# A change to a kernel

A Trainium2 kernel in raw Bass. Each change is traced through the code before it is run; then its result is given, and at the end why.

## The inputs

From the reference program:

~~~python
D_MODEL = 2048
BATCH = 1
SEQ = 256
DEPTH = 2
HEAD_DIM = 128
N_HEADS_A = D_MODEL // HEAD_DIM
N_KV_A = 4
ROT_DIM = HEAD_DIM // 4
IDX_HEADS = 16
IDX_DIM = 64
IDX_ROT = IDX_DIM // 4
TOPK_MAX = 256
N_HEADS_B = D_MODEL // HEAD_DIM
N_KV_B = 4
BLOCK_Q = 128
PLE_DIM = 256
ROPE_THETA = 500000.0
LN_EPS = 1e-5
N_A_LAYERS = DEPTH // 2
N_B_LAYERS = DEPTH - N_A_LAYERS
ALPHA = (2.0 * DEPTH) ** 0.25
BETA = (8.0 * DEPTH) ** -0.25
WIDTH_A = N_HEADS_A * HEAD_DIM
KVW_A = N_KV_A * HEAD_DIM
SPLITS_A = tuple(int(c) for c in np.cumsum([WIDTH_A, KVW_A, KVW_A, WIDTH_A, IDX_HEADS * IDX_DIM, IDX_DIM]))
COLS_A = WIDTH_A + 2 * KVW_A + WIDTH_A + IDX_HEADS * IDX_DIM + IDX_DIM + IDX_HEADS
WIDTH_B = N_HEADS_B * HEAD_DIM
KVW_B = N_KV_B * HEAD_DIM
DEPTH_2 = 1
MIX_WIDTH = D_MODEL
MLA_WIDTH = D_MODEL // 2
HGRN_WIDTH = MIX_WIDTH - MLA_WIDTH
MLA_HEADS = 8
MLA_V_DIM = MLA_WIDTH // MLA_HEADS
MLA_NOPE_DIM = 128
MLA_ROPE_DIM = 64
MLA_Q_RANK = D_MODEL // 4
N_MOD = 6
def setup_inputs(seed=0):
    out = dict(first_inputs(seed))
    for name, value in second_inputs(seed + 1).items():
        if name != "x":
            out[name + "_2"] = value
    return out
def setup_inputs(seed=0):
    import zlib
    import numpy as np
    out = dict(_drawn_inputs(seed))
    spreads = {}
    factors = {'b_mod_2': 3.718,
     'post_mix_g_2': 4.153,
     'pre_mlp_g_2': 4.052,
     'post_mlp_g_2': 4.531,
     'q_norm_g_2': 8.0,
     'kv_norm_g_2': 8.0,
     'hgrn_norm_g_2': 18.612,
     'hgrn_lb_logits_fwd_2': 4.75,
     'hgrn_lb_logits_bwd_2': 4.359}
    for name, (base, spread) in spreads.items():
        noise = np.random.default_rng([zlib.crc32(name.encode()), seed]).standard_normal(out[name].shape)
        drawn = base * np.exp(spread * noise) if base else spread * noise
        out[name] = __import__('jax').numpy.asarray(drawn.astype(out[name].dtype))
    for name, factor in factors.items():
        out[name] = (out[name] * factor).astype(out[name].dtype)
    return out
~~~

## The kernel

This version passes the check below. Parts that the changes do not touch are left out, as marked.

~~~python
from collections import defaultdict, namedtuple
from contextlib import ExitStack
import concourse.bass as bass
from concourse import mybir
F32 = mybir.dt.float32
F32R = mybir.dt.float32r
I32 = mybir.dt.int32
U8 = mybir.dt.uint8
ACT = mybir.ActivationFunctionType
ALU = mybir.AluOpType
AXX = mybir.AxisListType.X
P = 128
RB = 2
T = RB * P
D = 2048
KT = D // P
# ... lines 17 to 19 left out
GROUP = NH // NKV
# ... lines 21 to 25 left out
LN_EPS, RMS_EPS = 1e-5, 1e-6
NEG = -1e30
# ... lines 28 to 41 left out
ROUNDS = N_SEL // 8
MLA_STD_SLOT = 36
# ... lines 44 to 50 stand in the diff
    ("b_kvq", 6, (0, 3, 3, 3, 2, 2), 4, 512), ("b_gate", 4, (2, 2, 2, 2), 4, 512), ("b_out", 4, (0, 2, 2, 2), 4, 512),
    ("ple1", 4, (0, 2, 2, 2), 4, 512),
    ("c_f", 4, (0, 3, 3, 3), 4, 512), ("c_hq", 2, (3, 3), 4, 512), ("c_hi", 2, (0, 0), 4, 512), ("c_mla", 2, (0, 0), 4, 416),
# ... lines 54 to 56 left out
THREE_RAW = ("c_hi", "c_mla", "c_hg", "uq", "ukv")
BY_ROWS = ("c_hi", "c_mla", "c_hg")
# ... lines 59 to 65 stand in the diff
def plan():
    out, v, g, s, m = {}, 0, 0, 0, 0
    for n, (name, units, mods, kq, width) in enumerate(STAGES):
        nxt = STAGES[n + 1][0] if n + 1 < len(STAGES) else None
        q0, t0 = [], []
# ... lines 71 to 80 left out
PLAN = plan()
def raw_plan():
    at, slots, counts, before = 0, [], [], []
    last, n = [-1] * 4, [0] * 4
    for st in PLAN.values():
        places = range(3 if st.name in THREE_RAW else 4)
        for _ in range(4 * st.units + sum(st.mods)):
# ... lines 88 to 91 left out
            before.append(last[k])
            last[k] = at
# ... lines 94 to 105 stand in the diff
    for st in PLAN.values():
        for u in range(st.units):
# ... lines 108 to 114 left out
def quarter_at(st, u, j):
    return st.q0[u] + j + LEAD[st.mods[u]][j]
# ... lines 117 to 130 left out
class Lane:
# ... lines 132 to 134 left out
    def at(self, key="step"):
        return self.base.get(key, 0) + self.n[key]
    def did(self, ins):
        ins.then_inc(self.step, 1)
        self.n["step"] += 1
    def sync(self):
        self.eng.wait_ge(self.step, self.at())
    def link(self, ins):
        self.did(ins)
        self.sync()
    def loop(self, count, per, body, first=0):
# ... lines 146 to 176 left out
def crossed(x, half, flip=False):
    (plane, _), d = x.ap[1], 0
# ... lines 179 to 181 left out
def build(nc, d, out):
    ctx = ExitStack()
    with ctx:
# ... lines 185 to 187 left out
        def _(eng):
            sync_program(nc, eng, m, d, out)
        @block.gpsimd
        def _(eng):
            pool_program(nc, eng, m, d)
        @block.scalar
        def _(eng):
            scalar_program(nc, eng, m, d)
        @block.vector
        def _(eng):
            vector_program(nc, eng, m, d)
        @block.tensor
        def _(eng):
            tensor_program(nc, eng, m, d)
def memory(nc, ctx, d, out):
    m = Names()
    def sb(name, shape, dt=F32):
        return ctx.enter_context(nc.sbuf_tensor(name, shape, dt))
    def ps(name, shape):
        return ctx.enter_context(nc.psum_tensor(name, shape, F32))
    def sem(name):
        return ctx.enter_context(nc.semaphore(name))
    arena = nc.alloc_sbuf_tensor("arena", [P, WORDS], F32)
    base = nc.lookup_mloc(arena).addr
    def at(name, word, shape, dt=F32):
        n = 1
        for x in shape[1:]:
            n *= x
        assert word + (n // 4 if dt == U8 else n) <= WORDS, (name, word + n)
        return nc.alloc_sbuf_tensor_at(name, shape, dt, offset=base + 4 * word)
# ... lines 218 to 228 left out
    m.spare = [[at(f"w_{part}_spare_{n}", word, [P, 2048], F32R) for part, word in zip(("high", "low"), words)] for n, words in enumerate(SPARE_SLOTS)]
    m.xh, m.xl = sb("x_high", [P, KT, T], F32R), sb("x_low", [P, KT, T], F32R)
    m.const = sb("const", [P, NCONST])
    m.ident, m.ones = m.const[:, C_IDENT:C_IDENT + P], m.const[:, C_ONES:C_ONES + P]
    m.tri, m.late, m.ge = (m.const[:, c:c + P] for c in (C_TRI, C_LATE, C_GE))
    m.cond = sb("cond_row", [P, D])
    m.modc = sb("mod_columns", [P, MOD_TILES])
    m.modr = sb("mod_rows", [64, P])
# ... lines 237 to 239 left out
    m.cs = sb("cos_sin", [P, 2, RB, NROT])
    m.st = sb("stats", [P, RB, 4, 6])
    m.mv = sb("mean_var", [P, 2 * RB, 2])
# ... lines 243 to 248 stand in the diff
    m.posf = at("positions_f", 4104, [P, 2 * RB])
    m.ang = at("angles", 4112, [P, RB, NROT])
# ... lines 251 to 319 left out
    m.h_md = at("h_spans", 18432, [P, 2, 9, P], F32R)
    m.h_mask = at("h_level_masks", 22784, [P, LEVELS - 1, P], U8)
# ... lines 322 to 329 stand in the diff
    m.ur = at("u_rows", 16384, [P, 2, RB, 512])
    m.z_pg = at_raw("z_row_post", 2048 * RAW_LAST[0][1], [P, D])
# ... lines 332 to 335 left out
    m.mod_d = nc.dram_tensor("mod_row", (6 * D,), F32).ap()
    m.res_d = nc.dram_tensor("residual_kept", (T, D), F32).ap()
    m.s_landed = [sem(f"quarter_landed_{j}") for j in range(4)]
    m.s_raw_used = sem("raw_used")
    m.s_w_high = sem("w_high")
    m.s_w_used = sem("w_used")
    m.s_x_high_ready = sem("x_high_ready")
    m.s_x_low_ready = sem("x_low_ready")
    m.s_y_ready = sem("y_ready")
# ... lines 345 to 350 left out
    m.s_rows2_landed = sem("rows2_landed")
    m.s_gain_rows_landed = sem("gain_rows_landed")
# ... lines 353 to 359 left out
    m.s_brow_landed = sem("brow_landed")
# ... lines 361 to 369 left out
    m.s_om_rows = sem("mix_rows_whole")
    m.s_var_ready = sem("var_ready")
# ... lines 372 to 431 left out
    m.s_m_done = sem("m_done")
# ... lines 433 to 454 left out
    m.s_h_qc = sem("h_qc")
# ... lines 456 to 461 stand in the diff
    m.s_h_mul = sem("h_mul")
# ... lines 463 to 471 left out
    m.s_g_free = [sem(f"product_free_{b}") for b in range(2)]
# ... lines 473 to 478 stand in the diff
def gemm_turns(st, turn, tail):
# ... lines 480 to 483 left out
def mod_gains(d, first):
# ... lines 485 to 491 stand in the diff
def scores(m, c):
# ... lines 493 to 497 left out
def sync_program(nc, sp, m, d, out):
    lane = Lane(sp, m.s_pe_step)
    def load_quarter(st, u, j, src):
        at = quarter_at(st, u, j)
        if RAW_BEFORE[at] >= 0:
            sp.wait_ge(m.s_raw_used, RAW_BEFORE[at] + 5)
        k = RAW_SLOT[at]
        sp.dma_start(m.raw[:, k, 0:st.kq * st.width], src).then_inc(m.s_landed[k], 16)
    def load_tile(at, src):
        sp.wait_ge(m.s_raw_used, RAW_BEFORE[at] + 5)
        k = RAW_SLOT[at]
        sp.dma_start(m.raw[:, k, :], src).then_inc(m.s_landed[k], 16)
    def load_unit(name, u, after=()):
        st = PLAN[name]
        for j in range(4):
            load_quarter(st, u, j, d.w[name][u, j])
            tile = tile_at(st, u, j)
            if tile:
                load_tile(tile[1], d.w_mod[tile[0]])
            if (u, j) in after:
                after[u, j]()
    def gemm(name, before_tail=None, next_too=True, after=()):
        st = PLAN[name]
# ... lines 521 to 530 left out
    def bring(tile, src, s):
        sp.dma_start(tile, src).then_inc(s, 16)
# ... lines 533 to 544 left out
    bring(m.h_mask[:], d.level_masks.rearrange("p (a b) -> p a b", a=LEVELS - 1), m.s_h_consts)
    with nc.allow_non_contiguous_dma(reason="128 gains"):
# ... lines 547 to 552 stand in the diff
        sp.wait_ge(m.s_a_done, NKV)
        bring(m.res[:], d.x.rearrange(tokens, p=P), m.s_x_landed)
# ... lines 555 to 578 left out
    bring(m.res_d.rearrange(tokens, p=P), m.res[:], m.s_res_stored)
    def unit_by_unit(name):
        for u in range(1 if name == "c_f" else 0, PLAN[name].units):
            load_unit(name, u)
            if name == "c_f" and u in (1, 2):
                sp.wait_ge(m.s_w_used, 4 * PLAN["c_f"].g0 + 8)
# ... lines 585 to 587 left out
            if name == "c_f" and u == 3:
                sp.wait_ge(m.s_w_used, 4 * (PLAN["c_f"].g0 + 2) + 4)
# ... lines 590 to 596 left out
    bring(m.cond[:], rows(d.c, D), m.s_cond_landed)
    unit_by_unit("c_om")
    def x_rows():
# ... lines 600 to 613 stand in the diff
    for rb in range(RB):
# ... lines 615 to 619 left out
    lane = Lane(pool, m.s_pool_step)
# ... lines 621 to 633 left out
def scalar_program(nc, act, m, d):
    lane = Lane(act, m.s_act_step)
    def high(st, u, js=range(4), aside=None):
# ... lines 637 to 644 left out
    def high_unit(name, u, js=range(4), aside=None):
        high(PLAN[name], u, js, aside)
# ... lines 647 to 649 left out
    def mod_store(part, first, last):
        act.wait_ge(m.s_mod_row, part)
        act.dma_start(m.mod_d[P * first:P * last].rearrange("(c p) -> c p", p=P), m.modr[0:last - first, :]).then_inc(m.s_mod_stored, 16)
    def mod_bias(first, last):
        act.dma_start(m.brow[0:last - first, :], d.b_mod.rearrange("(c p) -> c p", p=P)[first:last, :]).then_inc(m.s_brow_landed, 16)
        act.wait_ge(m.s_gain_ones, 1)
        for row, gain in mod_gains(d, first):
            act.dma_start(m.grow[row:row + KT, :], gain.rearrange("(c p) -> c p", p=P)).then_inc(m.s_brow_landed, 16)
    def gemm(name, take, next_too=True, late=0, aside=None):
        st = PLAN[name]
# ... lines 660 to 702 left out
    def std(first=0, last=RB):
# ... lines 704 to 706 left out
    def row_high(items, some):
        for i in some:
            rb, c = items[i]
            n = lane.n["T"]
            act.wait_ge(m.s_t_full[n % 2], n // 2 + 1)
            act.activation(m.xh[:, 4 * c:4 * c + 4, P * rb:P * rb + P], m.t[:, n % 2, :].rearrange("p (k t) -> p k t", k=4), ACT.Copy)\
               .then_inc(m.s_x_high_ready, 1)
            lane.n["T"] += 1
# ... lines 715 to 804 left out
    def rows_in(name, between=None):
# ... lines 806 to 819 left out
    high_unit("b_kvq", 0, [2])
    high_columns(4, 2)
    high_unit("b_kvq", 0, [3])
# ... lines 823 to 829 stand in the diff
            act.activation(m.b_kt[:].rearrange("p (a k) t -> p a (k t)", a=2), m.t[:], ACT.Copy).then_inc(m.s_b_k_copied, 1)
        t = b - B_DOTS_AT
        if 0 <= t < PAIRS:
            act.wait_ge(m.s_b_z, t + 1)
            for hh, bank in enumerate((m.t[:, 1], m.u[:, 1])):
# ... lines 835 to 837 left out
                act.activation(m.b_z11[:, h:h + HD], bank[:, T:384], ACT.Copy, scale=HD ** -0.5).then_inc(m.s_b_zc, 1)
        t = b - B_DOTS_AT + 1
        if 0 <= t < PAIRS:
            act.wait_ge(m.s_b_qtp, t + 1)
            act.activation(m.b_qt[:, t % 2], m.t[:, 0, :], ACT.Copy).then_inc(m.s_b_qtc, 1)
# ... lines 843 to 875 left out
        st = PLAN["ple1"]
# ... lines 877 to 940 left out
        st, done = PLAN[name], first
# ... lines 942 to 959 left out
    def ahead_of(name):
        st = PLAN[name]
        def ahead(u, j):
# ... lines 963 to 966 left out
            elif (name, j) != ("c_hg", 3):
                high_unit(st.next, 0, [j - 1])
        return ahead
    act.wait_ge(m.s_h_consts, 64)
# ... lines 971 to 977 stand in the diff
            std(0, 2 * RB)
    by_rows("c_mla", 2, m.pm, ACT.Copy, 0, heads_slot, ahead_of("c_mla"))
    by_rows("c_hg", 4, m.pg, ACT.Silu, 0, with_norm, ahead_of("c_hg"))
    for q, bank in enumerate((m.u[:, 0], m.u[:, 1], m.g[:, 3])):
        act.wait_ge(m.s_m_pmt, q + 1)
        act.activation(m.xh[:, 2 * q:2 * q + 2, :], bank.rearrange("p (k t) -> p k t", k=2), ACT.Copy).then_inc(m.s_m_pmh, 1)
# ... lines 984 to 989 left out
    act.activation(m.mq[:].rearrange("p r h e -> p (r h) e")[:, :, NOPE + ROPE:], m.ones[:, 0:ROPE].unsqueeze(1).broadcast_to((P, RB * MH, ROPE)),
                   ACT.Copy, scale=0.0).then_inc(m.s_m_pad, 1)
# ... lines 992 to 1012 left out
    def mla_slot(n):
# ... lines 1014 to 1029 left out
        if 0 <= h < MH and odd:
# ... lines 1031 to 1033 left out
            for rb in range(RB):
                act.activation(m.m_lg[:, rb], m.t[:, 1, T * rb:T * rb + T], ACT.Exp, scale=mscale, bias=m.m_nm[:, h % 2, rb:rb + 1],
                               accum_out=m.m_sum[:, h % 2, rb:rb + 1]).then_inc(m.s_m_p, 1)
    oh, om = PLAN["c_oh"], PLAN["c_om"]
    for b in range(8):
        u, j = divmod(b, 4)
        for rb in range(RB):
            mla_slot(2 * b + rb)
        if b % 2:
            k = (b // 2) % 2
            act.wait_ge(m.s_w_used, 4 * (oh.g0 + u) + 4 + j + 1)
            act.activation(m.mix[:, :, 512 * (b // 2):512 * (b // 2) + 512], m.g[:, 2 * k:2 * k + 2, :], ACT.Copy).then_inc(m.s_g_free[k], 1)
        st, v = (oh, b + 3) if b + 3 < 8 else (om, b - 5)
# ... lines 1047 to 1049 left out
    high(om, 0, [3])
    mla_slot(18)
    mla_slot(19)
# ... lines 1053 to 1077 stand in the diff
    def squares(q, k):
        act.wait_ge(m.s_w_used, 4 * (mlp.g0 + 8 * q + k) + 8)
        lane.did(act.activation(m.ur[:, k % 2], m.g[:, 2 * (k % 2):2 * (k % 2) + 2, :], ACT.Relu))
        act.wait_ge(m.s_act_step, lane.at())
        act.activation(m.ur[:, k % 2], m.ur[:, k % 2], ACT.Square).then_inc(m.s_g_free[k % 2], 1)
    def u_high(q, k):
        for half in range(2):
            b = (mlp_t0 + half) % 2
            act.wait_ge(m.s_t_full[b], (mlp_t0 + half) // 2 + 4 * q + k + 1)
            act.activation(m.uh[:, 4 * k + 2 * half:4 * k + 2 * half + 2, :], m.t[:, b, :].rearrange("p (k t) -> p k t", k=2), ACT.Copy)\
               .then_inc(m.s_x_high_ready, 1)
# ... lines 1089 to 1107 left out
    for rb in range(RB):
        std(rb, rb + 1)
def vector_program(nc, dve, m, d):
    lane = Lane(dve, m.s_dve_step)
    stt = dve.scalar_tensor_tensor
    def low(st, u, js=range(4), aside=None):
        n = st.kq * st.width
        for j in js:
            at = quarter_at(st, u, j)
            dve.wait_ge(m.s_w_high, 4 * (st.g0 + u) + j + 1)
            hi, lo = (split_tile(m, which, st, u, j, 0, n) for which in range(2))
            dve.tensor_tensor(lo, m.raw[:, RAW_SLOT[at], 0:n], hi.bitcast(F32), ALU.subtract).then_inc(m.s_raw_used, 1)
            tile = tile_at(st, u, j)
            if tile:
                mod_tile(*tile)
            if aside:
                aside(j)
    def low_unit(name, u, js=range(4), aside=None):
        low(PLAN[name], u, js, aside)
    def mod_tile(tile, at):
        dve.wait_ge(m.s_landed[RAW_SLOT[at]], 16 * RAW_COUNT[at])
        w = m.raw[:, RAW_SLOT[at], :]
# ... lines 1130 to 1140 stand in the diff
        dve.wait_ge(m.s_w_used, 4 * (st.g0 + 2 * i + k) + 8)
    def gemm(name, take=None, next_too=True, late=0, aside=None):
        st = PLAN[name]
# ... lines 1144 to 1184 left out
        st = PLAN[name]
# ... lines 1186 to 1188 left out
    def rope(x, heads, half, rates, rb, tmp, out=None):
# ... lines 1190 to 1198 left out
    def inverse_std(first=0, last=RB):
# ... lines 1200 to 1202 left out
    def row_low(items, i):
        rb, c = items[i]
        n = lane.n["T"]
        dve.wait_ge(m.s_x_high_ready, lane.n["xh"] + 1)
        k, t = slice(4 * c, 4 * c + 4), slice(P * rb, P * rb + P)
        dve.tensor_tensor(m.xl[:, k, t], m.t[:, n % 2, :].rearrange("p (k t) -> p k t", k=4), m.xh[:, k, t].bitcast(F32), ALU.subtract)\
           .then_inc(m.s_t_free[n % 2], 1)
        lane.n["T"] += 1
        lane.n["xh"] += 1
    def spread(n_chunks):
        for rb in range(RB):
# ... lines 1214 to 1219 left out
    def row_mean_square(rb):
        mean, var = m.mv[:, rb, 0:1], m.mv[:, rb, 1:2]
        lane.link(dve.tensor_tensor(m.msq[:, rb:rb + 1], mean, mean, ALU.mult))
        stt(m.msq[:, rb:rb + 1], m.msq[:, rb:rb + 1], RMS_EPS, var, ALU.add, ALU.add).then_inc(m.s_var_ready, 1)
    def chunk(c):
        return slice(512 * c, 512 * c + 512)
# ... lines 1226 to 1260 left out
    for rb in range(RB):
# ... lines 1262 to 1266 left out
    for part in (TWO_PI_HI, TWO_PI_MID, TWO_PI_LO):
# ... lines 1268 to 1275 left out
    for rb in range(RB):
# ... lines 1277 to 1310 left out
    for rb in range(RB):
# ... lines 1312 to 1317 left out
        for lg, first, last in ((lg0, 0, P), (lg1, P, 384)):
# ... lines 1319 to 1326 left out
    def head_low(bank, h):
        xl, xh = (x[:, bass.ds(h, 1), :].rearrange("p k t -> p (k t)") for x in (m.xl, m.xh))
        return dve.tensor_tensor(xl, m.t[:, bank, T:2 * T], xh.bitcast(F32), ALU.subtract)
    def group_low(c, high_ready, done):
        dve.wait_ge(high_ready, c + 1)
        xl, xh = (x[:, GROUP * c:GROUP * c + GROUP, :].rearrange("p (a k) t -> p a (k t)", a=2) for x in (m.xl, m.xh))
# ... lines 1333 to 1355 left out
    def norm_and_embed(name_out, name_ple, layer):
        def add(st, i, k):
# ... lines 1358 to 1367 left out
        gemm(name_out, add, late=2)
# ... lines 1369 to 1379 left out
        def whole(rb):
            x = m.res[:, rb, chunk(3)]
            if rb == 0:
                dve.wait_ge(m.s_first_rows, 1 + layer)
                lane.link(stt(x, x, ALPHA, m.g[:, 2, :], ALU.mult, ALU.add))
            else:
                product_done(st_out, 1, 1)
                stt(x, x, ALPHA, m.g[:, 3, :], ALU.mult, ALU.add).then_inc(m.s_g_free[1], 1)
                dve.wait_ge(m.s_g_free[1], st_out.s0 // 2 + 3)
            lane.link(dve.bn_stats(m.st[:, rb, 3, :], x))
            lane.link(dve.bn_aggr(m.mv[:, rb, :], m.st[:, rb, 0:4, :]))
            dve.tensor_scalar(m.msq[:, rb:rb + 1], m.mv[:, rb, 1:2], LN_EPS, None, ALU.add).then_inc(m.s_var_ready, 1)
            if rb == 0:
                dve.wait_ge(m.s_rows_landed, 32 * (layer + 1))
            centred(rb, 0)
            inverse_std(rb, rb + 1)
            shifted(rb, 0)
# ... lines 1397 to 1484 left out
    def normed(x, gain, shift, out, following):
        def scaled(c):
            for rb in range(RB):
                lane.did(stt(out[:, rb, chunk(c)], x[:, rb, chunk(c)], m.rstd[:, rb:rb + 1], gain[:, chunk(c)], ALU.mult, ALU.mult))
            lane.sync()
            o = out[:, :, chunk(c)]
            dve.tensor_tensor(o, o, shift[:, chunk(c)].unsqueeze(1).broadcast_to((P, RB, 512)), ALU.add).then_inc(m.s_y_ready, 1)
            lane.n["y"] += 1
# ... lines 1493 to 1526 left out
    def forget(st, i, k):
        def bound(dr):
            dve.wait_ge(m.s_h_rows, 32 * (dr + 1))
            b = m.h_l0[:, dr, 0]
            dve.tensor_tensor(b, b, m.h_l0[:, dr, 1], ALU.subtract).then_inc(m.s_h_lb, 1)
# ... lines 1532 to 1541 left out
    low_unit("c_hq", 0, [3])
    def last_forget(st, i, k):
        if k == 0:
# ... lines 1545 to 1551 stand in the diff
        lf = m.h_lf[:].rearrange("p r (a c) -> p a r c", a=2)[:, :, :, HD * h:HD * h + HD]
        for dr in range(2):
            ins = dve.tensor_tensor(m.h_lfl[:, dr], lf[:, dr], m.h_lfh[:, dr].bitcast(F32), ALU.subtract)
# ... lines 1555 to 1557 left out
    def decayed(h, group):
        dve.wait_ge(m.s_h_ex, 4 * h + 2 * group + 2)
        for l in range(4):
            half = P >> (4 * group + l)
# ... lines 1562 to 1665 left out
    for rb in range(RB):
# ... lines 1667 to 1684 left out
    for rb in range(RB):
# ... lines 1686 to 1692 left out
    def mla_slot(n):
# ... lines 1694 to 1708 left out
        if 0 <= h - 2 < MH and not odd:
# ... lines 1710 to 1715 stand in the diff
        mla_slot(2 * b)
# ... lines 1717 to 1720 left out
    def add_mix(b):
        k = b % 2
        dve.wait_ge(m.s_w_used, 4 * om.g0 + 4 + b + 1)
# ... lines 1724 to 1743 stand in the diff
    for k in range(2):
        dve.wait_ge(m.s_g_free[k], om.s0 // 2 + 1)
# ... lines 1746 to 1748 left out
    mla_slot(19)
# ... lines 1750 to 1823 stand in the diff
    def hidden_low(q, k):
        for half in range(2):
            b = (t0 + half) % 2
            dve.wait_ge(m.s_x_high_ready, x0 + 8 * q + 2 * k + half + 1)
            s = slice(4 * k + 2 * half, 4 * k + 2 * half + 2)
            dve.tensor_tensor(m.ul[:, s, :], m.t[:, b, :].rearrange("p (k t) -> p k t", k=2), m.uh[:, s, :].bitcast(F32), ALU.subtract)\
               .then_inc(m.s_t_free[b], 1)
    def hidden_quarter(q, last):
        for k in range(8):
# ... lines 1833 to 1842 left out
            if k < 7 or not last:
# ... lines 1844 to 1850 stand in the diff
                    return
                dve.wait_ge(m.s_w_used, 4 * (mlp.g0 + 8 * q + k) + 8)
# ... lines 1853 to 1856 left out
                if last:
                    dve.wait_ge(m.s_g_free[k % 2], mlp.s0 // 2 + 4 * q + k // 2 + 2)
# ... lines 1859 to 1865 left out
    for rb in range(RB):
# ... lines 1867 to 1880 left out
def tensor_program(nc, pe, m, d):
    lane = Lane(pe, m.s_pe_step)
    def quarter(st, u, j, pair, x0, first, last, xh=m.xh, xl=m.xl, middle=None):
# ... lines 1884 to 1895 left out
    def half(st, u, j, bank, rb, x0, first, last, between=None, xh=m.xh, xl=m.xl):
        for kk in range(st.kq):
            if between and kk in between:
                between[kk]()
            hi, lo = (split_tile(m, which, st, u, j, st.width * kk, st.width * kk + st.width) for which in range(2))
            for n, (x, w) in enumerate(((xh, hi), (xh, lo), (xl, hi))):
                ins = pe.matmul(bank[:, 0:st.width], x[:, x0 + kk, P * rb:P * rb + P], w,
                                start=first and kk == 0 and n == 0, stop=last and kk == st.kq - 1 and n == 2)
        return ins
    def unit(st, u, half_s, pair, xh=m.xh, xl=m.xl, aside=None):
# ... lines 1906 to 1911 left out
        def last(st, u, half_s, pair, aside, xh=m.xh, xl=m.xl):
# ... lines 1913 to 1926 left out
    def gemm(name, after=None, first=None, aside=None, last=None):
        st = PLAN[name]
        def pair(i, first=None):
# ... lines 1930 to 1940 left out
    def mod_turn(first, last):
        n = last - first
        pe.transpose(m.u[0:n, 0, 0:P], m.modc[:, first:last], m.ident).then_inc(m.s_mod_turned, 1)
# ... lines 1944 to 1949 left out
        for kt in range(2):
# ... lines 1951 to 1988 left out
    def rows_arriving(x, items, turns, first=(0, 2), kept_rows=False):
        n, y = None, None
        def turn(i):
            rb, c = items[i]
            pe.wait_ge(m.s_y_ready, y + i + 1)
            b = bank_for_columns()
            for kt in range(4):
                ins = pe.transpose(m.t[:, b, P * kt:P * kt + P], x[:, rb, 512 * c + P * kt:512 * c + P * kt + P], m.ident)
            ins.then_inc(m.s_t_full[b], 1)
        def begin():
            nonlocal n, y
            n, y = lane.n["T"], lane.n["y"]
            turn(0)
        def go(st):
            if n is None:
                begin()
            if not kept_rows:
                pe.wait_ge(m.s_g_free[0], st.s0 // 2 + 1)
            for i, (rb, c) in enumerate(items):
                if kept_rows and (rb, c) == (1, 0):
                    pe.wait_ge(m.s_g_free[0], st.s0 // 2 + 1)
                pe.wait_ge(m.s_t_free[(n + i) % 2], (n + i) // 2 + 2)
                pe.wait_ge(m.s_raw_used, quarter_at(st, 0, c) + 5)
                between = {at: (lambda: turn(nth)) for at, nth in [turns[i]]} if i in turns else None
                ins = half(st, 0, c, m.g[:, rb], rb, 4 * c, c == 0, c == 3, between)
                if (1 - rb, c) in items[:i]:
                    ins.then_inc(m.s_w_used, 1)
            lane.n["y"] += len(items)
        return {first[0]: begin, first[1]: lambda: turn(1)}, go
# ... lines 2018 to 2089 left out
        for n, (lg, first) in enumerate(((lg0, 0), (lg1, 0), (lg1, P))):
# ... lines 2091 to 2135 left out
    def norm_and_embed(name_out, name_ple, layer, first, last=None):
        between, go = rows_arriving(m.res, ROWS_THREE, TURNS_AHEAD)
# ... lines 2138 to 2183 left out
    def later_sums(c):
        pe.wait_ge(m.s_b_spr, 2 * c + 2)
        first, second = m.b_sp[c], m.b_sp2[c]
# ... lines 2187 to 2214 left out
    between, go = rows_arriving(m.c_h, ROWS_THREE, TURNS_AHEAD_C, (1, 3))
    norm_and_embed("b_out", "ple1", 1, groups_arriving(m.s_b_done, lambda: b_columns(3)), row_by_row(between, 3))
    gemm("c_f", None, go)
# ... lines 2218 to 2224 stand in the diff
    pe.wait_ge(m.s_g_free[0], (hq.s0 + hq.units) // 2 + 1)
    def spans(h, group, dr, banks):
# ... lines 2227 to 2308 left out
        st = PLAN[name]
# ... lines 2310 to 2327 left out
        for kt in range(2):
# ... lines 2329 to 2332 left out
    for rb in range(RB):
# ... lines 2334 to 2342 left out
    for st, x0 in ((uq, 0), (ukv, 4)):
# ... lines 2344 to 2403 left out
    oh, om = PLAN["c_oh"], PLAN["c_om"]
    for b in range(8):
        u, j = divmod(b, 4)
        k = (b // 2) % 2
        if b % 2 == 0:
            pe.wait_ge(m.s_g_free[k], (oh.s0 + b // 2) // 2 + 1)
        pe.wait_ge(m.s_raw_used, quarter_at(oh, u, j) + 5)
        for rb in range(RB):
            ins = half(oh, u, j, m.g[:, 2 * k + rb], rb, 8 + 4 * (b % 2), b % 2 == 0, b % 2 == 1)
            if rb:
# ... lines 2414 to 2439 stand in the diff
        for half in range(2):
            b = (t0 + half) % 2
            pe.wait_ge(m.s_t_free[b], (t0 + half) // 2 + 4 * q + k + 1)
            blocks(b, lambda kt, rb: m.ur[:, k % 2, rb, T * half + P * kt:T * half + P * kt + P])
    def hidden_quarter(q, first=None, last=False):
        for k in range(8):
# ... lines 2446 to 2448 left out
            elif k == 4:
                pe.wait_ge(m.s_g_free[0], mlp.s0 // 2 + 4 * q + 3)
                for j in range(4):
                    if j == 2:
                        hidden_columns(q, 3)
                    for half in range(2):
                        pe.wait_ge(m.s_t_free[(t0 + half) % 2], (t0 + half) // 2 + 4 * q + j + 2)
# ... lines 2456 to 2466 left out
def shape_constants():
# ... lines 2468 to 2474 stand in the diff
    tau, spans = s, np.zeros((P, 2, 9, P))
# ... lines 2476 to 2479 left out
    def level(l):
        half = P >> l
# ... lines 2482 to 2491 left out
def packed(inputs):
# ... lines 2493 to 2517 left out
    out["x_t"] = x.T.reshape(KT, P, T).transpose(1, 0, 2)
# ... lines 2519 to 2525 stand in the diff
def program(nc, arrays):
    import numpy as np
# ... lines 2528 to 2534 left out
    d.positions = a["positions"]
    d.positions_2 = a["positions_2"]
    d.w = {name: a[f"w_{name}"] for name in PLAN}
    d.ln_g = a["ln_g"]
    d.ln_b = a["ln_b"]
# ... lines 2540 to 2542 left out
    d.w_mod = a["w_mod"].rearrange("(n p) k -> n p k", p=P)
# ... lines 2544 to 2550 stand in the diff
    d.hgrn_g = a["hgrn_norm_g_2"][0]
# ... lines 2552 to 2568 left out
~~~

## The check

Each version is built for the chip and then run in the instruction-level simulator with its race detector on. The run must end, and the outputs must be finite and agree with the reference within bounds. A version can fail by a data race, a semaphore race, a deadlock, NaN or inf, wrong values, a read of memory that it has not written, or a refusal by the build. The simulator fills memory that was never written with NaN and refuses most reads of bytes that still belong to an earlier tile.

## Change 1, to the kernel above

~~~diff
--- before.py
+++ after.py
@@ -44,7 +44,7 @@
 MLA_FIRST_SLOT = 1
 C_IDENT, C_ONES, C_TRI, C_LATE, C_GE, C_ROT = 0, 128, 256, 384, 512, 640
 C_PLUS = C_ROT
-NCONST = C_PLUS + 2
+NCONST = C_PLUS + 1
 STAGES = [
     ("a_idx", 4, (0, 0, 0, 0), 4, 276), ("a_qkv", 6, (2, 2, 2, 2, 2, 2), 4, 512), ("a_gate", 4, (2, 2, 2, 2), 4, 512),
     ("a_out", 4, (0, 2, 2, 2), 4, 512), ("ple0", 4, (0, 2, 2, 2), 4, 512),
@@ -59,7 +59,7 @@
 PRODUCTS = {"uq": 4, "ukv": 4, "c_oh": 4, "c_om": 8}
 LEAD = {0: (0, 0, 0, 0, 0), 2: (0, 0, 1, 1, 2), 3: (0, 0, 1, 2, 3)}
 MOD_TILES = 6 * D // P
-MODS_FIRST, MODS_MIXER, MODS_LAST = 32, 80, 96
+MODS_FIRST, MODS_GATE, MODS_MIXER, MODS_LAST = 32, 48, 80, 96
 Stage = namedtuple("Stage", "name units mods kq width q0 t0 g0 s0 next")
 class Names:
     pass
@@ -94,12 +94,14 @@
             at += 1
     return slots, counts, before, sorted((last[k], k) for k in range(4))
 RAW_SLOT, RAW_COUNT, RAW_BEFORE, RAW_LAST = raw_plan()
-SPARE_SLOTS = ((18432, 20480), (13312, 15360), (8192, 6144))
+SPARE_SLOTS = ((18432, 20480), (13312, 15360), (8192, 6144), (8192, 14336), (12288, 16384))
 def slots_for(name, u, j):
     out = name in ("a_out", "b_out") and (u, j) >= (0, 3)
-    spare = (out or name in ("ple0", "b_kvq", "ple1") or (name == "c_f" and u < 2),
+    mixer_end = (name == "c_om" and (u, j) >= (1, 1)) or (name == "mlp" and u == 0)
+    spare = (out or name in ("ple0", "b_kvq", "ple1", "c_om") or (name == "c_f" and u < 2) or mixer_end,
              out or (name in ("ple0", "ple1") and u == 0),
-             name == "c_f" and (0, 1) <= (u, j) < (2, 0))
+             name == "c_f" and (0, 1) <= (u, j) < (2, 0),
+             mixer_end, mixer_end)
     return [k for k in range(RING)] + [RING + n for n, free in enumerate(spare) if free]
 def ring_plan():
     slots, before, last = [], [], [-1] * (RING + len(SPARE_SLOTS))
@@ -243,6 +245,8 @@
     m.rstd = sb("rstd", [P, 2 * RB])
     m.msq = sb("mean_square", [P, 2 * RB])
     m.x_sq = sb("x_square_sums", [P, RB, 4])
+    m.m_sq = sb("mix_square_sums", [P, RB, 4])
+    m.mcol = sb("mlp_norm_columns", [P, 3 * KT])
     m.dummy = sb("credit_word", [P, 1])
     m.res = at("residual", 0, [P, RB, D])
     m.posi = at("positions_i", 4096, [P, 2 * RB], I32)
@@ -322,8 +326,8 @@
     m.h_ng = at("h_norm_g", 23008, [P, 1])
     m.mix = at("mix", 4096, [P, RB, D])
     m.x_pg = at("x_row_post", 10240, [P, D])
-    m.x_g1 = at("x_row_gain", 12288, [P, D])
-    m.x_sh = at("x_row_shift", 16384, [P, D])
+    m.h_cols = at("mlp_normed_columns", 22528, [P, 2, 512])
+    m.mix_sq = at("mix_squares", 23552, [P, 2, 512])
     m.y = at("mlp_sum", 4096, [P, RB, D])
     m.uh = at("u_high", 8192, [P, KT, T], F32R)
     m.ul = at("u_low", 12288, [P, KT, T], F32R)
@@ -456,6 +460,10 @@
     m.s_h_kc = sem("h_kc")
     m.s_h_k1 = sem("h_keys")
     m.s_x_sq = sem("x_squares")
+    m.s_mix_added = sem("mix_added")
+    m.s_mix_sq = sem("mix_squares_summed")
+    m.s_mcol_landed = sem("mlp_columns_landed")
+    m.s_mcol = sem("mlp_columns")
     m.s_x_added = sem("x_added")
     m.s_h_d = sem("h_d")
     m.s_h_ex = sem("h_ex")
@@ -473,6 +481,7 @@
     m.s_t_full = [sem(f"transposed_full_{b}") for b in range(2)]
     m.s_t_free = [sem(f"transposed_free_{b}") for b in range(2)]
     return m
+ROWS_FOUR = ((0, 0), (0, 1), (0, 2), (0, 3), (1, 0), (1, 1), (1, 2), (1, 3))
 ROWS_THREE = ((0, 0), (0, 1), (0, 2), (1, 0), (1, 1), (1, 2), (0, 3), (1, 3))
 TURNS_AHEAD = {0: (1, 2), 2: (1, 3), 3: (1, 4), 4: (0, 5), 5: (0, 6), 6: (1, 7)}
 TURNS_AHEAD_C = {**TURNS_AHEAD, 2: (2, 3)}
@@ -485,7 +494,7 @@
     if first == 0:
         return [(KT, d.pre_mix_g)]
     if first == MODS_FIRST:
-        return [(0, d.post_mix_g), (2 * KT, d.pre_mlp_g)]
+        return [(0, d.post_mix_g)]
     return [(0, d.post_mlp_g)]
 def rows(ap, n):
     return ap.rearrange("(o n) -> o n", o=1).broadcast_to((P, n))
@@ -547,6 +556,7 @@
         bring(m.h_ng[:], d.hgrn_g.rearrange("(p o) -> p o", o=1), m.s_h_consts)
     bring(m.m_rg[:, 0:QRANK], rows(d.q_norm_g, QRANK), m.s_h_consts)
     bring(m.m_rg[:, QRANK:], rows(d.kv_norm_g, KVRANK), m.s_h_consts)
+    bring(m.mcol[:], d.mlp_columns, m.s_mcol_landed)
     for name in ("a_qkv", "a_gate"):
         gemm(name)
     def x_rows_in():
@@ -600,14 +610,11 @@
         sp.wait_ge(m.s_m_done, MH + 2)
         sp.wait_ge(m.s_mod_stored, 48)
         bring(m.x_pg[:], rows(m.mod_d[2 * D:3 * D], D), m.s_gain_rows_landed)
-        bring(m.x_g1[:], rows(m.mod_d[4 * D:5 * D], D), m.s_gain_rows_landed)
         sp.wait_ge(m.s_res_stored, 16)
         bring(m.res[:], m.res_d.rearrange(tokens, p=P), m.s_res2_landed)
-        bring(m.x_sh[:], rows(m.mod_d[3 * D:4 * D], D), m.s_rows2_landed)
-    x_rows()
     mlp = PLAN["mlp"]
     for u in range(mlp.units):
-        load_unit("mlp", u)
+        load_unit("mlp", u, {(0, 1): x_rows})
     sp.wait_ge(m.s_raw_used, RAW_LAST[0][0] + 5)
     sp.wait_ge(m.s_mod_stored, 64)
     bring(m.z_pg[:], rows(m.mod_d[5 * D:6 * D], D), m.s_rows2_landed)
@@ -823,7 +830,7 @@
     high_columns(8, 4)
     gemm("b_kvq", keep(m.pb, 0))
     mod_store(1, 0, MODS_FIRST)
-    mod_bias(MODS_FIRST, MODS_MIXER)
+    mod_bias(MODS_FIRST, MODS_GATE)
     def scores_aside(b):
         if b == B_KEYS_AT:
             act.wait_ge(m.s_b_k_t, 1)
@@ -971,7 +978,7 @@
     log_f_high(0)
     high_unit("c_hi", 0, [2])
     by_rows("c_hi", 0, m.pv, ACT.Copy, 0, heads_slot, ahead_of("c_hi"))
-    mod_store(2, MODS_FIRST, MODS_MIXER)
+    mod_store(2, MODS_FIRST, MODS_GATE)
     def with_norm(n):
         heads_slot(n)
         if n == MLA_STD_SLOT:
@@ -1053,25 +1060,54 @@
     high(om, 1, [0])
     mla_slot(20)
     high(om, 1, [1, 2, 3])
+    high_unit("mlp", 0, [0])
     mod_bias(MODS_MIXER, MODS_LAST)
     act.wait_ge(m.s_cond_landed, 32)
     act.activation(m.cond[:], m.cond[:], ACT.Silu).then_inc(m.s_cond_ready, 1)
-    high_unit("mlp", 0, [0])
+    high_unit("mlp", 0, [1])
+    def mix_squares(rb, c):
+        if rb == 0:
+            act.wait_ge(m.s_mix_added, c + 1)
+        else:
+            act.wait_ge(m.s_g_free[c % 2], (om.s0 + 4 + c) // 2 + 2)
+        if 4 * rb + c >= 2:
+            act.wait_ge(m.s_mix_sq, 4 * rb + c - 1)
+        act.activation(m.mix_sq[:, c % 2], m.mix[:, rb, 512 * c:512 * c + 512], ACT.Square, accum_out=m.m_sq[:, rb, c:c + 1]).then_inc(m.s_mix_sq, 1)
+    def row_columns(i):
+        rb, c = ROWS_FOUR[i]
+        n = lane.n["T"]
+        act.wait_ge(m.s_t_full[n % 2], n // 2 + 1)
+        for kt in range(4):
+            k = 4 * c + kt
+            lane.did(act.activation(m.h_cols[:, n % 2, P * kt:P * kt + P], m.t[:, n % 2, P * kt:P * kt + P], ACT.Identity,
+                                    scale=m.mcol[:, KT + k:KT + k + 1], bias=m.mcol[:, k:k + 1]))
+        lane.sync()
+        act.activation(m.xh[:, 4 * c:4 * c + 4, P * rb:P * rb + P], m.h_cols[:, n % 2, :].rearrange("p (k t) -> p k t", k=4), ACT.Copy)\
+           .then_inc(m.s_x_high_ready, 1)
+        lane.n["T"] += 1
     def whole(rb):
         std(rb, rb + 1)
         for c in range(4):
             act.wait_ge(m.s_x_added, 4 * rb + c + 1)
             act.activation(m.mix[:, rb, 512 * c:512 * c + 512], m.res[:, rb, 512 * c:512 * c + 512], ACT.Square, accum_out=m.x_sq[:, rb, c:c + 1]).then_inc(m.s_x_sq, 1)
+            if rb and c == 1:
+                row_columns(2)
         std(rb, rb + 1)
+    for c in range(4):
+        mix_squares(0, c)
     whole(0)
-    high_unit("mlp", 0, [1])
-    row_high(ROWS_THREE, [0, 1])
+    mix_squares(1, 0)
+    mix_squares(1, 1)
+    act.wait_ge(m.s_mcol, 1)
+    row_columns(0)
     high_unit("mlp", 0, [2])
-    row_high(ROWS_THREE, [2])
+    mix_squares(1, 2)
+    row_columns(1)
+    mix_squares(1, 3)
+    high_unit("mlp", 0, [3])
     whole(1)
-    row_high(ROWS_THREE, [3, 4])
-    high_unit("mlp", 0, [3])
-    row_high(ROWS_THREE, [5, 6, 7])
+    for i in range(3, 8):
+        row_columns(i)
     mlp = PLAN["mlp"]
     def mlp_high(q, k, js=range(4)):
         high(mlp, 8 * q + k, js)
@@ -1130,11 +1166,11 @@
         stt(w, w, 1.0, m.cond[:], ALU.mult, ALU.mult, accum_out=m.modc[:, tile:tile + 1]).then_inc(m.s_raw_used, 1)
     def mod_rows(part, first, last):
         dve.wait_ge(m.s_mod_turned, part)
-        dve.wait_ge(m.s_brow_landed, 16 * (2, 5, 7)[part - 1])
+        dve.wait_ge(m.s_brow_landed, 16 * (2, 4, 6)[part - 1])
         dve.wait_ge(m.s_mod_stored, 16 * part)
         n = last - first
         lane.link(dve.tensor_tensor(m.modr[0:n, :], m.u[0:n, 0, 0:P], m.brow[0:n, :], ALU.add))
-        plus = m.const[0:n, C_PLUS + part - 1:C_PLUS + part] if part < 3 else 0.0
+        plus = m.const[0:n, C_PLUS + part - 1:C_PLUS + part] if part == 1 else 0.0
         lane.link(stt(m.modr[0:n, :], m.modr[0:n, :], plus, m.grow[0:n, :], ALU.add, ALU.mult))
         dve.memset(m.grow[:], 1.0).then_inc(m.s_mod_row, 1)
     def product_done(st, i, k):
@@ -1545,7 +1581,7 @@
             dve.wait_ge(m.s_h_fr, 3)
             forget_gates(3)
     gemm("c_hq", last_forget, late=2)
-    mod_rows(2, MODS_FIRST, MODS_MIXER)
+    mod_rows(2, MODS_FIRST, MODS_GATE)
     dve.wait_ge(m.s_h_consts, 64)
     def log_f_low(h):
         dve.wait_ge(m.s_h_lfh, h + 1)
@@ -1710,6 +1746,9 @@
             c = h - 2
             dve.wait_ge(m.s_m_xh, c + 1)
             dve.tensor_tensor(m.xl[:, c, :], m.u[:, 1, T:2 * T], m.xh[:, c, :].bitcast(F32), ALU.subtract).then_inc(m.s_m_done, 1)
+    dve.wait_ge(m.s_mcol_landed, 16)
+    lane.link(dve.tensor_tensor(m.mcol[:, 0:2 * KT], m.mcol[:, 0:2 * KT], m.modc[:, MODS_GATE:MODS_MIXER], ALU.add))
+    stt(m.mcol[:, KT:2 * KT], m.mcol[:, KT:2 * KT], 1.0, m.mcol[:, 2 * KT:3 * KT], ALU.add, ALU.mult).then_inc(m.s_mcol, 1)
     oh, om = PLAN["c_oh"], PLAN["c_om"]
     low(oh, 0, [1, 2])
     for b in range(8):
@@ -1724,20 +1763,15 @@
         x = m.mix[:, :, chunk(b % 4)]
         dve.tensor_tensor(x, x, m.g[:, 2 * k:2 * k + 2, :], ALU.add).then_inc(m.s_g_free[k], 1)
         dve.wait_ge(m.s_g_free[k], (om.s0 + b) // 2 + 2)
-        if b >= 4:
-            for rb in range(RB):
-                lane.did(dve.bn_stats(m.st[:, rb, b % 4, :], m.mix[:, rb, chunk(b % 4)]))
     def add_row(b, rb):
         k, c = b % 2, b % 4
         x = m.mix[:, rb, chunk(c)]
         if rb == 0:
-            dve.wait_ge(m.s_om_rows, b - 5)
-            lane.link(dve.tensor_tensor(x, x, m.g[:, 2 * k, :], ALU.add))
+            dve.wait_ge(m.s_om_rows, c + 1)
+            dve.tensor_tensor(x, x, m.g[:, 2 * k, :], ALU.add).then_inc(m.s_mix_added, 1)
         else:
             dve.wait_ge(m.s_w_used, 4 * om.g0 + 4 + b + 1)
             dve.tensor_tensor(x, x, m.g[:, 2 * k + 1, :], ALU.add).then_inc(m.s_g_free[k], 1)
-            dve.wait_ge(m.s_g_free[k], (om.s0 + b) // 2 + 2)
-        lane.did(dve.bn_stats(m.st[:, rb, c, :], x))
     mla_slot(16)
     low(om, 0, [2])
     mla_slot(17)
@@ -1750,74 +1784,82 @@
     add_mix(1)
     low(om, 1, [0])
     mla_slot(20)
+    low(om, 1, [1])
     add_mix(2)
-    low(om, 1, [1])
+    low(om, 1, [2])
+    low(om, 1, [3])
     add_mix(3)
-    low(om, 1, [2])
-    add_mix(4)
-    low(om, 1, [3])
-    add_mix(5)
-    def mix_gain(c):
-        x = m.mix[:, :, chunk(c)]
-        lane.did(dve.tensor_tensor(x, x, m.x_pg[:, chunk(c)].unsqueeze(1).broadcast_to((P, RB, 512)), ALU.mult))
-    def mix_gain_row(rb, c):
+    low_unit("mlp", 0, [0])
+    def mix_gain(rb, c):
+        dve.wait_ge(m.s_mix_sq, 4 * rb + c + 1)
         x = m.mix[:, rb, chunk(c)]
         lane.did(dve.tensor_tensor(x, x, m.x_pg[:, chunk(c)], ALU.mult))
-    def whole(rb, between=None):
-        lane.sync()
-        lane.link(dve.bn_aggr(m.mv[:, rb, :], m.st[:, rb, 0:4, :]))
-        row_mean_square(rb)
-        for c in (2, 3):
-            mix_gain_row(rb, c)
+    def mean_of(sums, rb):
+        lane.link(dve.tensor_reduce(m.msq[:, rb:rb + 1], sums[:, rb, :], AXX, ALU.add))
+        dve.tensor_scalar(m.msq[:, rb:rb + 1], m.msq[:, rb:rb + 1], 1.0 / D, RMS_EPS, ALU.mult, ALU.add).then_inc(m.s_var_ready, 1)
+    def whole(rb):
+        dve.wait_ge(m.s_mix_sq, 4 * rb + 4)
+        mean_of(m.m_sq, rb)
+        mix_gain(rb, 3)
         inverse_std(rb, rb + 1)
-        if between:
-            between()
         for c in range(4):
             x = m.res[:, rb, chunk(c)]
             stt(x, m.mix[:, rb, chunk(c)], m.rstd[:, rb:rb + 1], x, ALU.mult, ALU.add).then_inc(m.s_x_added, 1)
     def second(rb):
         dve.wait_ge(m.s_x_sq, 4 * rb + 4)
-        lane.link(dve.tensor_reduce(m.msq[:, rb:rb + 1], m.x_sq[:, rb, :], AXX, ALU.add))
-        dve.tensor_scalar(m.msq[:, rb:rb + 1], m.msq[:, rb:rb + 1], 1.0 / D, RMS_EPS, ALU.mult, ALU.add).then_inc(m.s_var_ready, 1)
+        mean_of(m.x_sq, rb)
         inverse_std(rb, rb + 1)
-    def mlp_normed(rb, c):
-        o = m.mix[:, rb, chunk(c)]
-        lane.link(stt(o, m.res[:, rb, chunk(c)], m.rstd[:, rb:rb + 1], m.x_g1[:, chunk(c)], ALU.mult, ALU.mult))
-        dve.tensor_tensor(o, o, m.x_sh[:, chunk(c)], ALU.add).then_inc(m.s_y_ready, 1)
+    def scaled(rb, c):
+        dve.tensor_scalar(m.mix[:, rb, chunk(c)], m.res[:, rb, chunk(c)], m.rstd[:, rb:rb + 1], None, ALU.mult).then_inc(m.s_y_ready, 1)
         lane.n["y"] += 1
-    dve.wait_ge(m.s_gain_rows_landed, 32)
-    lane.sync()
-    mix_gain(0)
+    def columns_low(i):
+        rb, c = ROWS_FOUR[i]
+        n = lane.n["T"]
+        dve.wait_ge(m.s_x_high_ready, lane.n["xh"] + 1)
+        k, t = slice(4 * c, 4 * c + 4), slice(P * rb, P * rb + P)
+        dve.tensor_tensor(m.xl[:, k, t], m.h_cols[:, n % 2, :].rearrange("p (k t) -> p k t", k=4), m.xh[:, k, t].bitcast(F32), ALU.subtract)\
+           .then_inc(m.s_t_free[n % 2], 1)
+        lane.n["T"] += 1
+        lane.n["xh"] += 1
+    add_row(4, 0)
+    low_unit("mlp", 0, [1])
+    add_row(5, 0)
+    dve.wait_ge(m.s_gain_rows_landed, 16)
+    mix_gain(0, 0)
     add_row(6, 0)
-    mix_gain(1)
+    mix_gain(0, 1)
     add_row(7, 0)
+    mix_gain(0, 2)
     dve.wait_ge(m.s_res2_landed, 16)
+    add_row(4, 1)
     whole(0)
+    add_row(5, 1)
+    second(0)
+    scaled(0, 0)
+    mix_gain(1, 0)
     add_row(6, 1)
-    second(0)
-    dve.wait_ge(m.s_rows2_landed, 48)
-    mlp_normed(0, 0)
-    low_unit("mlp", 0, [0])
-    row_low(ROWS_THREE, 0)
-    mlp_normed(0, 1)
-    low_unit("mlp", 0, [1])
-    row_low(ROWS_THREE, 1)
-    mlp_normed(0, 2)
+    mix_gain(1, 1)
+    scaled(0, 1)
+    columns_low(0)
+    low_unit("mlp", 0, [2])
+    mix_gain(1, 2)
     add_row(7, 1)
-    whole(1, lambda: row_low(ROWS_THREE, 2))
-    low_unit("mlp", 0, [2])
+    scaled(0, 2)
+    scaled(0, 3)
+    columns_low(1)
+    whole(1)
+    columns_low(2)
     second(1)
-    mlp_normed(1, 0)
-    mlp_normed(1, 1)
-    row_low(ROWS_THREE, 3)
-    mlp_normed(1, 2)
-    row_low(ROWS_THREE, 4)
-    mlp_normed(0, 3)
-    row_low(ROWS_THREE, 5)
+    scaled(1, 0)
     low_unit("mlp", 0, [3])
-    row_low(ROWS_THREE, 6)
-    mlp_normed(1, 3)
-    row_low(ROWS_THREE, 7)
+    columns_low(3)
+    scaled(1, 1)
+    columns_low(4)
+    scaled(1, 2)
+    columns_low(5)
+    scaled(1, 3)
+    columns_low(6)
+    columns_low(7)
     mlp = PLAN["mlp"]
     dve.wait_ge(m.s_cond_ready, 2)
     t0, x0 = lane.n["T"], lane.n["xh"]
@@ -1844,7 +1886,7 @@
                 low(mlp, 8 * q + k + 1, [3])
             if k >= 4:
                 if last and k == 7:
-                    dve.wait_ge(m.s_rows2_landed, 64)
+                    dve.wait_ge(m.s_rows2_landed, 48)
                     lane.sync()
                     for c in range(3):
                         gain_chunk(c)
@@ -2218,7 +2260,7 @@
     gemm("c_hq")
     pe.wait_ge(m.s_ple_free, 9)
     pe.wait_ge(m.s_raw_used, PLAN["c_hi"].q0[0] + 4)
-    mod_turn(MODS_FIRST, MODS_MIXER)
+    mod_turn(MODS_FIRST, MODS_GATE)
     pe.wait_ge(m.s_h_md, 2)
     columns_split()
     hq = PLAN["c_hq"]
@@ -2414,26 +2456,30 @@
                 ins.then_inc(m.s_w_used, 1)
             mla_slot(2 * b + rb)
     rest = list(range(16, MLA_FIRST_SLOT + 2 * MH + 4))
-    for b in range(6):
-        u, j = divmod(b, 4)
+    for j in range(4):
         k = j % 2
-        pe.wait_ge(m.s_g_free[k], (om.s0 + b) // 2 + 1)
+        pe.wait_ge(m.s_g_free[k], (om.s0 + j) // 2 + 1)
         if j == 0:
-            pe.wait_ge(m.s_m_done, 4 + 4 * u + 2)
-        pe.wait_ge(m.s_raw_used, quarter_at(om, u, j) + 5)
+            pe.wait_ge(m.s_m_done, 4 + 2)
+        pe.wait_ge(m.s_raw_used, quarter_at(om, 0, j) + 5)
         for rb in range(RB):
-            ins = half(om, u, j, m.g[:, 2 * k + rb], rb, 4 * u, True, True)
+            ins = half(om, 0, j, m.g[:, 2 * k + rb], rb, 0, True, True)
             if rb:
                 ins.then_inc(m.s_w_used, 1)
             if rest:
                 mla_slot(rest.pop(0))
+    mlp = PLAN["mlp"]
+    between, first = rows_arriving(m.mix, ROWS_FOUR, {i: ((1, 3)[i] if i < 2 else 3 if i == 3 else 2, i + 1) for i in range(7)}, kept_rows=True)
+    pe.wait_ge(m.s_m_done, 4 + 4 + 2)
     for rb in range(RB):
-        for j in range(2, 4):
-            pe.wait_ge(m.s_g_free[j % 2], (om.s0 + 4 + j) // 2 + 1)
+        for j in range(4):
+            if rb or j < 2:
+                pe.wait_ge(m.s_g_free[j % 2], (om.s0 + 4 + j) // 2 + 1)
+            else:
+                pe.wait_ge(m.s_mix_added, j - 1)
             pe.wait_ge(m.s_raw_used, quarter_at(om, 1, j) + 5)
-            half(om, 1, j, m.g[:, 2 * (j % 2) + rb], rb, 4, True, True).then_inc(m.s_w_used if rb else m.s_om_rows, 1)
-    mlp = PLAN["mlp"]
-    _, first = rows_arriving(m.mix, ROWS_THREE, {i: ((1, 3)[i] if i < 2 else 2, i + 1) for i in range(7)}, kept_rows=True)
+            early = {2: between[0]} if (rb, j) == (1, 3) else None
+            half(om, 1, j, m.g[:, 2 * (j % 2) + rb], rb, 4, True, True, early).then_inc(m.s_w_used if rb else m.s_om_rows, 1)
     t0 = lane.n["T"] + 8
     def hidden_columns(q, k):
         pe.wait_ge(m.s_g_free[k % 2], mlp.s0 // 2 + 4 * q + k // 2 + 2)
@@ -2468,7 +2514,7 @@
     import numpy as np
     i = np.arange(P)
     s, t = i[:, None], i[None, :]
-    const = np.concatenate([np.eye(P), np.ones((P, P)), np.where(t <= s, 0.0, NEG), np.where(s < t, 0.0, NEG), s >= t, s // KT == 1, s // KT == 2], axis=1)
+    const = np.concatenate([np.eye(P), np.ones((P, P)), np.where(t <= s, 0.0, NEG), np.where(s < t, 0.0, NEG), s >= t, s // KT == 1], axis=1)
     def inverse(base, half):
         return 1.0 / np.float32(base) ** (np.arange(half, dtype=np.float32) / np.float32(half))
     rates = np.tile(np.concatenate([inverse(500000.0, ROT_A), inverse(500000.0, ROT_I), inverse(10000.0, ROT_M)]), (P, 1))
@@ -2519,7 +2565,8 @@
     out["p_t"] = inputs["p"][:, 0].transpose(0, 2, 1).reshape(2, 2, P, T).transpose(0, 2, 1, 3)
     out["w_ple"] = inputs["w_ple"].reshape(2, 2, P, D).transpose(0, 2, 1, 3)
     out["w_mod"] = inputs["w_mod_2"][0].T
-    kept = ("x", "positions", "positions_2", "ln_g", "ln_b", "c_2", "b_mod_2", "pre_mix_g_2", "post_mix_g_2", "pre_mlp_g_2",
+    out["mlp_columns"] = np.concatenate([inputs["b_mod_2"][0].reshape(MOD_TILES, P)[MODS_GATE:MODS_MIXER], inputs["pre_mlp_g_2"][0].reshape(KT, P)]).T
+    kept = ("x", "positions", "positions_2", "ln_g", "ln_b", "c_2", "b_mod_2", "pre_mix_g_2", "post_mix_g_2",
             "post_mlp_g_2", "q_norm_g_2", "kv_norm_g_2", "hgrn_norm_g_2", "hgrn_lb_logits_fwd_2", "hgrn_lb_logits_bwd_2")
     out.update({name: inputs[name] for name in kept})
     return {name: np.ascontiguousarray(w) for name, w in out.items()}
@@ -2544,7 +2591,7 @@
     d.b_mod = a["b_mod_2"][0]
     d.pre_mix_g = a["pre_mix_g_2"][0]
     d.post_mix_g = a["post_mix_g_2"][0]
-    d.pre_mlp_g = a["pre_mlp_g_2"][0]
+    d.mlp_columns = a["mlp_columns"]
     d.post_mlp_g = a["post_mlp_g_2"][0]
     d.q_norm_g = a["q_norm_g_2"][0]
     d.kv_norm_g = a["kv_norm_g_2"][0]
~~~

### Trace

1. Hunks in order.
- Constants: `NCONST` loses a column; `MODS_GATE = 48`.
- `SPARE_SLOTS` gains words (8192, 14336) and (12288, 16384), for `c_om` from (1,1) and `mlp` unit 0. `c_om` also gains spare 0.
- New `m_sq`, `mcol`, `h_cols` (22528), `mix_sq` (23552), replacing `x_g1` and `x_sh`. Four semaphores are added, and `ROWS_FOUR`.
- `mod_gains`, `mod_bias`, `mod_store`, `mod_rows` and `mod_turn` shrink to tiles 32..47.
- Sync: `mcol` is loaded, `x_rows` moves behind mlp (0,1), and two row loads go.
- ACT: `mix_squares`, `row_columns`, new order.
- DVE: `mcol` arithmetic, `mean_of`, `scaled`, `columns_low`, new order.
- PE: all four chunks of om unit 1 go row by row; the first transpose is issued early, inside (rb 1, j 3).
- Host: `mlp_columns`, one column fewer in `const`.

2. Constants. `const` is 5*128 + 1 = 641 columns and `NCONST` is 641. Part 1 uses column 640. Part 2 covers only the gate chunk and needs no plus one, so `0.0` is right. Closed.

3. Landing counts. `s_brow_landed`: part 1 issues bias plus one gain (2), part 2 the same (4), part 3 the same (6), which matches `(2, 4, 6)`. `s_gain_rows_landed` now gets 16 and is awaited at 16. `s_rows2_landed` loses the shift row, so 64 becomes 48. `x_rows` reads `mod_d[2D:3D]`, which is tiles 32..47, stored by part 2. Closed.

4. `mcol` values. `mlp_columns` is bias rows 48..79, then the 16 gain rows, transposed to [128, 48]. Adding `modc[:, 48:80]` gives shift in 0..15 and scale in 16..31; the second instruction forms (scale + 1) * gain. ACT uses `scale=mcol[KT+k]` and `bias=mcol[k]`. Every [P,1] operand is fp32 in SBUF, which is legal. The `modc` columns were complete when the passing code turned tiles 32..79, and DVE waits on that turn in `mod_rows(2)`. ACT waits `s_mcol, 1`, behind a linked first instruction. Closed.

5. `mix_squares`. At i = 4rb+c >= 2 the wait `s_mix_sq >= i-1` covers instruction i-2, the last user of `mix_sq[:, c % 2]`. Row 0 waits `s_mix_added >= c+1`. Row 1 waits `g_free` at `(om.s0+4+c)//2+2`, the value the removed DVE wait used after the same add. `mix_gain` waits for square number 4rb+c+1, which orders it behind both the add and the read. Closed.

6. PE banks for om unit 1. Rb 0: j=0 bank 0, j=1 bank 2, j=2 bank 0 after `s_mix_added >= 1`, j=3 bank 2 after 2. DVE's `add_row(4,0)` and `add_row(5,0)` give these. Rb 1: j=2 needs `add_row(4,1)`, j=3 needs `add_row(5,1)`. Both come before DVE waits on the transposed data. `s_om_rows` reaches 1..4 and is awaited as c+1. Closed.

7. Does the early transpose block? `{2: between[0]}` calls `begin()` at kk=2 of (1,3), whose `turn(0)` waits `s_y_ready >= y+1`. DVE issues `scaled(0,0)` after `add_row(5,1)` and `second(0)`, neither of which needs (1,3). No cycle. `row_columns(1)` overwrites xh tiles 4..7 for tokens 0..127, which om rb 0 reads. Its transpose comes later on PE, and the Trainium skill (TensorE page) says matmuls complete in program order. Closed.

8. The remaining items of the first mlp unit: item 0 waits for `columns_low(0)` and low mlp (0,0); items 1 and 2 wait for the next ones, both ahead of `second(1)`. Items 3..7 follow `scaled(1,c)` one by one. DVE order gives each before it is needed. No cycle here.

9. What does the early `begin` do to build-time counters? In `rows_arriving`, `begin` takes `n = lane.n["T"]` and calls `turn(0)`, which takes `b = bank_for_columns()`. That helper's body is left out. It gets no argument, yet successive turns must alternate banks as `(n + i) % 2`. `go` ends with only `lane.n["y"] += len(items)`. So on the printed lines the T count can advance only in `bank_for_columns()`, once per turn.

10. Follow the count, with n the value before the first turn. In the old code `begin` ran inside `go`, later than `t0 = lane.n["T"] + 8`, so `t0` was n+8. Now the `for rb` loop has already executed `half(..., early)` for (1,3). `c_om` unit 1 walks four tiles from x0 = 4, so kk=2 exists and `begin` has run. `lane.n["T"]` is n+1, and the unchanged line `t0 = lane.n["T"] + 8` yields n+9.

11. Does another engine move with it? DVE sets `t0, x0 = lane.n["T"], lane.n["xh"]` after eight `columns_low`, so N = n+8. ACT has consumed eight `row_columns` as well; its `mlp_t0` line is left out, but it must pair with DVE's bank in `u_high`. PE alone holds N+1.

12. First hidden column, q=0, k=0, N even. PE half 0 takes bank 1, waiting `t_free[1] >= N/2+1`. Bank 1 has its initial credit plus N/2 frees, so the wait passes and PE fills bank 1. PE half 1 takes bank 0 and waits `t_free[0] >= (N+2)//2 + 1 = N/2+2`. Bank 0 has only N/2+1.

13. Who would give the missing free? DVE `hidden_low` half 0 releases bank N%2 = 0 after `s_x_high_ready`. That comes from ACT `u_high` half 0, which waits `t_full[0] >= N/2+1`. Bank 0 has been filled only N/2 times, and the next fill is the PE transpose that is waiting. PE, ACT and DVE wait in a ring.

14. N odd: PE half 0 takes bank 0, which is free. Half 1 takes bank 1 and waits (N+1)/2+1, while bank 1 stands at (N-1)/2+1 = (N+1)/2. DVE and ACT want bank 1 first. The same ring results, so parity does not rescue it.

15. Remaining places. Spare words 8192..10239 and 12288..18431 overlap `uh`, `ul` and `ur`, but `squares(0,0)` waits for unit 0 to be used. `h_cols` begins at 22528, just past spare 0's end at 22527. What MLA keeps in these words, and `WORDS`, are left out, so nothing is claimed from them.

16. Weighing. The counts, values and banks up to the first mlp unit close. The PE `t0` is one too high because the first turn is now traced before it. The inference rests on `bank_for_columns()` advancing T, which the printed lines leave as the only possibility. The outcome does not depend on schedule: the first hidden transpose pair should stop PE, ACT and DVE for ever.

Verdict before the run: it deadlocks (chance of passing: 10 in 100).

### Result

The version deadlocked.

~~~text
DeadlockException: Deadlock detected!
simulate(): machine quiescent with 27 timeline(s) still parked — deadlock:
  core 0 I-13411: parked on SemWait { wait: SyncWait { sync_type: semaphore, id: 249, ant_name: Some("transposed_free_0"), wait_mode: sem_ge_imm, wait_value: Some(24), wait_reg: None }, receive_overhead_ns: 29 }
  core 0 I-16657: parked on SemWait { wait: SyncWait { sync_type: semaphore, id: 96, ant_name: Some("barrier_Pool_Activation_PE_DVE_SP_gather"), wait_mode: sem_ge_imm, wait_value: Some(4), wait_reg: None }, receive_overhead_ns: 8 }
  core 0 I-2832: parked on SemWait { wait: SyncWait { sync_type: semaphore, id: 247, ant_name: Some("transposed_full_0"), wait_mode: sem_ge_imm, wait_value: Some(23), wait_reg: None }, receive_overhead_ns: 8 }
  core 0 I-5292: parked on SemWait { wait: SyncWait { sync_type: semaphore, id: 107, ant_name: Some("x_high_ready"), wait_mode: sem_ge_imm, wait_value: Some(49), wait_reg: None }, receive_overhead_ns: 7 }
[cut]
~~~

## Trying a fix

Steps 10 to 13 found it. The message fits with N = 44: I-13411 waits for `transposed_free_0` at 24 = N/2+2, PE's wait, and I-2832 for `transposed_full_0` at 23 = N/2+1, ACT's. I-5292's `x_high_ready` at 49 is likely `hidden_low`. The rest is cut. PE's `t0` must count seven remaining turns.

~~~diff
--- before.py
+++ after.py
@@ -2481,5 +2481,5 @@
             early = {2: between[0]} if (rb, j) == (1, 3) else None
             half(om, 1, j, m.g[:, 2 * (j % 2) + rb], rb, 4, True, True, early).then_inc(m.s_w_used if rb else m.s_om_rows, 1)
-    t0 = lane.n["T"] + 8
+    t0 = lane.n["T"] + 7
     def hidden_columns(q, k):
         pe.wait_ge(m.s_g_free[k % 2], mlp.s0 // 2 + 4 * q + k // 2 + 2)
~~~

`begin` has already taken one of the eight turns where `t0` is read, so adding seven gives N = 44, the base DVE has after eight `columns_low`. PE, ACT and DVE then take the same bank first, and the `k == 4` waits in `hidden_quarter` use the same corrected value. No count, space or order of the first unit changes. The risk is a later fault hidden by the stop, in the left-out hidden quarters or the last norm; it looks small. Chance of passing: 85 in 100.

The patched version passed the check.

The run confirms that PE's base was one turn too high; the patched version was not run on a chip. The patch cures the fault, adds no wait and gives up nothing of the change. That `begin` had taken exactly one turn rests on the left-out body of `bank_for_columns()`, and the pass bears it out. Taking `t0` with `+ 8` before the `for rb` loop would also mend it.

## Why change 1 failed

Before the change `begin` ran only inside `go`, after `t0` was taken, and that order protected the line. The rule is in the code: a base read from a Python counter must stand at the same count on each engine, whatever point of the trace it is read at. The waits are ordinary semaphore waits that no instruction can meet, so a chip would hang too.

The trace in hindsight. Steps 10 to 13 decided it, and they hold. Steps 9 and 11 rested on left-out lines, the body of `bank_for_columns()` and the `mlp_t0` line. The printed wait values and the pass of the patched version bear both out. Step 15 left MLA's use of the spare words and `WORDS` open; the patched version keeps those placements, which clears MLA's use in the simulator only, while `WORDS` is checked by the assertion in `at` when the program is built.

To carry over. When a transpose or other bank turn is issued earlier in a program that counts turns at build time, check each base taken from that counter (`t0 = lane.n["T"] + 8`) against the first turn's new place, and compare it with the base the other engines use.
